# A change to a kernel

A Trainium2 kernel in raw Bass. Each change is traced through the code before it is run; then its result is given, and at the end why.

## The inputs

From the reference program:

~~~python
D_MODEL = 2048
BATCH = 1
SEQ = 512
DEPTH = 1
DEC_BATCH = 8
DEC_SEQ = 8
PAST_LEN = 2048
PAGE_SIZE = 128
ATT_WIDTH = D_MODEL // 2
SSM_WIDTH = D_MODEL - ATT_WIDTH
HEAD_DIM = 128
N_ATT_HEADS = ATT_WIDTH // HEAD_DIM
SSM_GROUP = 16
N_SSM_GROUPS = SSM_WIDTH // SSM_GROUP
SSM_STATE = 64
D_FF = 4 * D_MODEL
Q_BLOCK = 128
ALPHA = (2 * DEPTH) ** 0.25
BETA = (8 * DEPTH) ** -0.25
LN_EPS = 1e-5
N_MOD = 6
IN_COLS = 3 * ATT_WIDTH + N_ATT_HEADS + SSM_WIDTH
SCALE = HEAD_DIM ** -0.5
FORGET_BIAS_LO = 2.0
FORGET_BIAS_HI = 10.0
kernel_name = "fox_s5_parallel_heads_deepnorm_adaln_step"
~~~

The reference program's inputs, by name, type and shape:

~~~text
x_prompt: float32 [1, 512, 2048]
x_sample: float32 [8, 8, 2048]
c_prompt: float32 [1, 2048]
c_sample: float32 [8, 2048]
cache_k: float32 [1, 160, 128, 8, 128]
cache_v: float32 [1, 160, 128, 8, 128]
cache_logf: float32 [1, 160, 128, 8]
state_ssm_re: float32 [1, 8, 64, 64]
state_ssm_im: float32 [1, 8, 64, 64]
page_table: int32 [8, 16]
w_ada: float32 [1, 2048, 12288]
b_ada: float32 [1, 12288]
w_in: float32 [1, 2048, 4104]
b_f: float32 [1, 8]
w_o: float32 [1, 2048, 2048]
a_re: float32 [1, 64, 64]
a_im: float32 [1, 64, 64]
log_dt: float32 [1, 64]
b_re: float32 [1, 64, 64, 16]
b_im: float32 [1, 64, 64, 16]
c_re: float32 [1, 64, 16, 64]
c_im: float32 [1, 64, 16, 64]
d_skip: float32 [1, 64, 16]
w_glu: float32 [1, 64, 16, 32]
b_glu: float32 [1, 64, 32]
ln1_g: float32 [1, 2048]
ln1_b: float32 [1, 2048]
w_up: float32 [1, 2048, 8192]
w_down: float32 [1, 8192, 2048]
ln2_g: float32 [1, 2048]
ln2_b: float32 [1, 2048]
~~~

## The kernel

This version passes the check below. Parts that the changes do not touch are left out, as marked.

~~~python
import math
from contextlib import ExitStack
import concourse.bass as bass
from concourse import mybir
ALU = mybir.AluOpType
ACT = mybir.ActivationFunctionType
AX = mybir.AxisListType
F32 = mybir.dt.float32
F32R = mybir.dt.float32r
I32 = mybir.dt.int32
P = 128
D = 2048
KC = D // P
SEQ = 512
NB = 8
NQ = 8
NS = NB * NQ
NT = SEQ // P
TILES = NT + 1
H = 8
DH = 128
AW = H * DH
# ... lines 23 to 45 left out
NR = 3
NW = 3
# ... lines 48 to 61 left out
def program(nc, a, o):
    with ExitStack() as ctx:
        base = 16512
        end = 229368
        def at(name, shape, off, dt=F32):
            n = 4
            for s in shape[1:]:
                n *= s
            assert base + off + n <= end, (name, base + off + n, end)
# ... lines 71 to 77 stand in the diff
                  "s_done": ("p_s", 32), "n_acc": ("p_acc", 8), "n_ev": ("p_n", 32), "mx": ("lf_w", 1),
                  "d_const": ("hsel", 1), "totl": ("lf_e", 1), "offs": ("f_acc", 1), "D": ("lg", 1),
                  "D_out": ("v_out", 64), "exp": ("p_T", 32), "pt_t": ("p_t", 32), "pt_ev": ("kout", 8),
                  "o_n": ("kturn", 8), "o_T": ("tokT", 3), "o_ev": ("lfT", 1), "z2": ("lfo", 1),
                  "mix_hi": ("X_re", 16), "mix_lo": ("X_im", 16), "mix_lo_v": ("silu", 1), "x1": ("X_t", 16), "r_hi": ("X_T", 16),
# ... lines 83 to 87 left out
        def B(name):
            return REUSED[name][1] if name in REUSED else 0
        def S(name):
            if name in REUSED:
                name = REUSED[name][0]
            if name not in sems:
                sems[name] = ctx.enter_context(nc.semaphore(name))
            return sems[name]
# ... lines 96 to 104 left out
        ident = const("ident", [P, P])
        diag = const("diag", [P, P])
        scT = const("scT", [P, KC, 32])
        later = const("later", [P, P])
        modT = const("modT", [P, NMOD * KC, 1 + NB])
        badaT = const("badaT", [P, NMOD * KC])
# ... lines 111 to 116 left out
        nfc = const("nfc", [H, SEQ + NS])
# ... lines 118 to 124 left out
        SL = GK * CW * 4
# ... lines 126 to 129 left out
        X0 = W0 + (NR + 2 * NW + 3) * SL
        xhi = at("xhi", [P, KC, SEQ], X0, F32R)
        xlo = at("xlo", [P, KC, SEQ], X0 + 32768, F32R)
        xsm = at("xsm", [P, KC, 2 * NS], X0 + 65536, F32R)
        R0 = X0 + 73728
        ps = [ctx.enter_context(nc.psum_tensor(f"ps{i}", [P, 512], F32)) for i in range(8)]
# ... lines 136 to 150 left out
        qT = at("qT", [P, H, SEQ], R0)
        kT = at("kT", [P, H, SEQ], R0 + 16384)
# ... lines 153 to 158 left out
        fcum = at("fcum", [H, SEQ + NS], R0 + 60160)
# ... lines 160 to 167 left out
        PJ = [("k", AW, 0), ("k", AW + CW, 1), ("q", 0, 0), ("q", CW, 1),
              ("v", 2 * AW, 0), ("v", 2 * AW + CW, 1), ("u", 3 * AW + H, 0), ("u", 3 * AW + H + CW, 1)]
        NGC = KC // GK
        def tile_rows(t):
            return P if t < NT else NS
        def split_act(e, g, gl, first, hid):
            e.wait_ge(S(f"raw_full{gl % NR}"), 16 * (g // NR) + 16)
            if not first:
                e.wait_ge(S("w_used"), g - NW + 1)
            nc.scalar.activation(whi[gl % NW][:, :, :], raw[gl % NR][:, :, :], ACT.Copy).then_inc(S("w_hi"), 1)
        def split_dve(e, g, gl):
            e.wait_ge(S("w_hi"), g + 1)
            nc.vector.tensor_tensor(wlo[gl % NW][:, :, :], raw[gl % NR][:, :, :],
                                    whi[gl % NW][:, :, :].bitcast(F32), ALU.subtract).then_inc(S("w_lo"), 1)
# ... lines 182 to 186 left out
        def pe_chunk(e, c, g0, gl0, kinds, nk, hi, lo, sm, free, after=None, need=None, close=True, end=None):
            for gi in range(nk // GK if end is None else end):
                e.wait_ge(S("w_lo"), g0 + gi + 1)
                hw, lw = whi[(gl0 + gi) % NW], wlo[(gl0 + gi) % NW]
                for k2 in range(GK):
                    k = gi * GK + k2
                    for t in range(TILES):
                        if need is not None and t in (0, NT):
                            need(k, t)
                        if k == 0 and free is not None:
                            free(e, t)
                        acc = ps[bank(t, c)]
                        st, en = k == 0, close and k == nk - 1
                        if t < NT and kinds == "w":
                            n = slice(t * P, t * P + P)
                            nc.tensor.matmul(acc[:, :], hw[:, k2, n], hi[:, k, :], start=st, stop=False)
                            nc.tensor.matmul(acc[:, :], hw[:, k2, n], lo[:, k, :], start=False, stop=False)
                            mm = nc.tensor.matmul(acc[:, :], lw[:, k2, n], hi[:, k, :], start=False, stop=en)
                        elif t < NT:
                            n = slice(t * P, t * P + P)
                            nc.tensor.matmul(acc[:, :], hi[:, k, n], hw[:, k2, :], start=st, stop=False)
                            nc.tensor.matmul(acc[:, :], lo[:, k, n], hw[:, k2, :], start=False, stop=False)
                            mm = nc.tensor.matmul(acc[:, :], hi[:, k, n], lw[:, k2, :], start=False, stop=en)
                        else:
                            nc.tensor.matmul(acc[:, :], sm[:, k, :], hw[:, k2, :], start=st, stop=False)
                            mm = nc.tensor.matmul(acc[:, :], sm[:, k, :], lw[:, k2, :], start=False, stop=en)
                            if k2 == GK - 1:
                                mm.then_inc(S("w_used"), 1)
                        if en and t < NT:
                            mm.then_inc(S(f"acc{t}"), 1)
                if after is not None:
                    after(g0 + gi)
        def norm_dve(e, own, name, src, t, wait, rnd=0, dst=None, st=None):
# ... lines 220 to 267 left out
        def turn_keep(e, t):
            for i, (tt, q) in enumerate(GROUPS):
# ... lines 270 to 277 left out
                nc.scalar.activation(dst, src, ACT.Copy).then_inc(S("a_val"), 1)
        def modulate(e, own, j):
# ... lines 280 to 293 left out
            for k in (4 * j + 1, 4 * j + 3):
                e.wait_ge(S("m_hi"), k + j + 1)
                nc.vector.tensor_tensor(xlo[:, k, :], xv[:, k, :], xhi[:, k, :].bitcast(F32),
                                        ALU.subtract).then_inc(S("m_low"), 1)
            e.wait_ge(S("m_hi"), 5 * j + 5)
            nc.vector.tensor_tensor(xsm[:, ks, NS:2 * NS], xsv[:, ks, :], xsm[:, ks, 0:NS].bitcast(F32),
                                    ALU.subtract).then_inc(S("m_low"), 1)
        def modulate_high(e, j):
            for k in range(4 * j, 4 * j + 4):
                e.wait_ge(S("m_val"), k + j + 1)
                nc.scalar.activation(xhi[:, k, :], xv[:, k, :], ACT.Copy).then_inc(S("m_hi"), 1)
            e.wait_ge(S("m_val"), 5 * j + 5)
            ks = slice(4 * j, 4 * j + 4)
            nc.scalar.activation(xsm[:, ks, 0:NS], xsv[:, ks, :], ACT.Copy).then_inc(S("m_hi"), 1)
        def modulate_low(e, k):
            e.wait_ge(S("m_hi"), k + k // 4 + 1)
            nc.gpsimd.tensor_tensor(xlo[:, k, :], xv[:, k, :], xhi[:, k, :].bitcast(F32),
                                    ALU.subtract).then_inc(S("m_lo"), 1)
# ... lines 312 to 345 left out
        def turn_act(e, name, i):
            e.wait_ge(S(name + "_val"), NGR + i + 1)
            nc.scalar.activation(turn_dst(i, 0), turn_src(i), ACT.Copy).then_inc(S(name + "_hi"), 1)
        def turn_pool(e, name, i):
            e.wait_ge(S(name + "_hi"), i + 1)
            nc.gpsimd.tensor_tensor(turn_dst(i, 1), turn_src(i), turn_dst(i, 0).bitcast(F32),
                                    ALU.subtract).then_inc(S(name + "_lo"), 1)
# ... lines 353 to 403 left out
        def ada_event_pe(e, ev):
            kind, m = ev
            i = gate_index(m)
            if kind == "turn":
# ... lines 408 to 412 left out
                for b in range(4):
                    mm = nc.tensor.transpose(ps[7][:, b * P:b * P + P], gpart[m % 2][:, b * P:b * P + P], ident[:, :])
# ... lines 415 to 417 left out
            for b in range(4):
                mm = nc.tensor.transpose(ps[7][0:1 + NB, b * P:b * P + P], modT[:, 4 * m + b, :], ident[:, :])
            mm.then_inc(S("gate_acc"), 1)
        def ada_slot(e, x):
# ... lines 422 to 426 left out
            for q in (2 * ph, 2 * ph + 1):
                g = (n - ADA1) * NGC + q
                e.wait_ge(S(f"adb_full{g % 3}"), ADB0[g % 3] + 16 * (g // 3) + 16)
                for k2 in range(GK):
                    k = q * GK + k2
                    j = k % 4
                    mm = nc.tensor.matmul(ps[5 + n % 2][32 * j:32 * j + 32, :], scT[:, k, :], adr[g % 3][:, k2, :],
                                          start=k < 4, stop=k >= KC - 4)
                mm.then_inc(S("ada_used"), 1)
            ev = ada_events(x)
            if ev:
                ada_event_pe(e, ev)
# ... lines 439 to 446 stand in the diff
        psum_ = at("psum_", [P, 4 * H], X0 + 61568)
# ... lines 448 to 453 stand in the diff
            e.wait_ge(S("w_used"), NGT)
            for i, src in enumerate([qs_d, o["k_sample"][0].rearrange("b q h d -> (b q) (h d)"), us_d]):
# ... lines 456 to 479 left out
                e.dma_start(U[s * GC:s * GC + GC, :, :], u_d.rearrange("(g c) s j -> s c g j", c=GC)[s]).then_inc(
                    S("U_in"), 16)
# ... lines 482 to 492 stand in the diff
            e.wait_ge(S("lfo"), 1)
            e.dma_start(o["logf_prompt"][0, 0].rearrange("(t p) h -> p t h", p=P), lfo[:, 0:NT, :]).then_inc(
                S("lf_out"), 16)
            e.dma_start(o["logf_sample"][0].rearrange("b q h -> (b q) h"), lfo[0:NS, NT, :]).then_inc(S("lf_out"), 16)
# ... lines 497 to 503 stand in the diff
            e.wait_ge(S("k_out1"), 32)
            e.wait_ge(S("bt_in"), 32)
            e.wait_ge(S("gain"), 1)
            sh = [P, GP, GC]
            kr, ki = (prm[:, i, :].unsqueeze(2).to_broadcast(sh) for i in (12, 13))
            for (dst, x1, x2, op) in ((0, 0, 1, ALU.subtract), (1, 1, 0, ALU.add)):
# ... lines 510 to 518 left out
            for i in range(2):
                done = ("Y_re", "Y_im")[i]
                for k in range(2):
                    gs = slice(GH * k, GH * k + GH)
                    sh = [P, GH, T + 1, GC]
                    pr, pi = (P9[:, :, x, gs].rearrange("p t g -> p g t").unsqueeze(3).to_broadcast(sh)
                              for x in (0, 1))
                    cr, ci = (cc[:, x, gs, :].unsqueeze(2).to_broadcast(sh) for x in (0, 1))
# ... lines 527 to 529 left out
                    nc.gpsimd.tensor_tensor(y, y, ytmp[:, :, :, :], (ALU.add, ALU.subtract)[i]).then_inc(S(done), 1)
                    e.wait_ge(S(done), k + 1)
        def p_pe(e):
# ... lines 533 to 537 left out
            for i in range(3):
                for b in range(8):
                    mm = nc.tensor.transpose(ps[2 + i][:, b * 64:b * 64 + 64], tok[:, i, b * P:b * P + P],
                                             ident[0:64, 0:64])
                mm.then_inc(S("tokT"), 1)
            e.wait_ge(S("prm_in"), 96)
            e.wait_ge(S("eye16"), 1)
            for i in range(2):
                nc.tensor.transpose(ps[0][:, i * 32:i * 32 + 32], prmr[:, i, :], ident[0:GP, 0:GP])
            nc.tensor.matmul(ps[0][:, 64:128], ones[:, :], ldi[:, :], start=True, stop=True)
            nc.tensor.transpose(ps[0][0:32, 256:288], d32i[:, :], ident[0:GP, 0:GP])
            for i in range(2):
                mm = nc.tensor.transpose(ps[0][:, 128 + 8 * i:136 + 8 * i], bgi[:, i, :, :].rearrange("k r e -> k (r e)"),
                                    ident[0:8, 0:8])
            mm.then_inc(S("prm_T"), 1)
            e.wait_ge(S("fcum"), 1)
            for t in range(NT):
                nc.tensor.transpose(ps[5][:, t * H:t * H + H], logf[:, t * P:t * P + P], ident[0:H, 0:H])
            nc.tensor.transpose(ps[5][0:NS, NT * H:NT * H + H], logf[:, SEQ:], ident[0:H, 0:H]).then_inc(S("lfT"), 1)
            for n in range(2 * NT):
                t, hh = n // 2, n % 2
                if n >= 2:
                    e.wait_ge(S("kout"), n - 1)
                for b in range(4):
                    mm = nc.tensor.transpose(ps[6 + n % 2][:, b * P:b * P + P],
                                             kT[:, 4 * hh + b, t * P:t * P + P], ident[:, :])
                mm.then_inc(S("kturn"), 1)
# ... lines 565 to 571 stand in the diff
                for i in range(NT):
# ... lines 573 to 581 stand in the diff
                    e.wait_ge(S("p_n"), n + 1)
                    if n >= 2:
                        e.wait_ge(S("p_T"), n - 1)
                    for k in range(i + 1):
                        mm = nc.tensor.transpose(ps[4 + i % 2][:, k * P:k * P + P], pb[h % 2][:, i, k * P:k * P + P],
                                                 ident[:, :])
                    mm.then_inc(S("p_t"), 1)
            def values(h):
# ... lines 590 to 594 left out
                for k in range(NT):
                    mm = nc.tensor.matmul(ps[6 + h % 2][:, k * P:SEQ], vtok[:, k, h * DH:h * DH + DH],
                                          pT[h % 2][:, k, k * P:SEQ], start=k == 0, stop=k == NT - 1,
                                          skip_group_check=True)
                mm.then_inc(S("p_acc"), 1)
            scores(0)
            for h in range(H):
                if h + 1 < H:
                    scores(h + 1)
# ... lines 604 to 609 stand in the diff
                        mm.then_inc(S("c_T"), 1)
                values(h)
        def p_dve(e):
            own = owns["dve"]
            ada_ready(e)
            for i, dst in enumerate([qTs, kTs]):
                e.wait_ge(S("tokT"), i + 1)
                nc.vector.tensor_scalar(dst[:, :, :], ps[2 + i][:, :].rearrange("p (b n) -> p b n", b=8),
                                        SCALE if i == 0 else 1.0, None, ALU.mult).then_inc(S("tok_ev"), 1)
            e.wait_ge(S("tokT"), 3)
# ... lines 620 to 622 left out
            own(nc.vector.tensor_copy(lfo[:, 0:NT, :], ps[5][:, 0:NT * H].rearrange("p (t h) -> p t h", h=H)))
            nc.vector.tensor_copy(lfo[0:NS, NT, :], ps[5][0:NS, NT * H:NT * H + H]).then_inc(S("lfo"), 1)
            e.wait_ge(S("csum_out0"), 64)
# ... lines 626 to 633 stand in the diff
                    e.wait_ge(S("p_s"), n + 1)
                    d = ps[i][:, i * P:i * P + P]
                    own(nc.vector.tensor_tensor(d, d, diag[:, :], ALU.add))
                    nc.vector.tensor_reduce(pmx[:, n:n + 1], ps[i][:, 0:(i + 1) * P], AX.X, ALU.max,
                                            negate=True).then_inc(S("p_mx"), 1)
            def inverses(h):
                for n in range(4 * h, 4 * h + NT):
                    e.wait_ge(S("p_exp"), n + 1)
# ... lines 642 to 662 stand in the diff
                    e.wait_ge(S("p_t"), 4 * (h - 1))
                for i in tiles:
                    n = 4 * h + i
# ... lines 666 to 675 left out
            def turned(h, tiles):
                for i in tiles:
                    n = 4 * h + i
                    e.wait_ge(S("p_t"), n + 1)
                    nc.scalar.activation(pT[h % 2][:, 0:i + 1, i * P:i * P + P],
                                         ps[4 + i % 2][:, 0:(i + 1) * P].rearrange("p (k n) -> p k n", n=P),
                                         ACT.Copy).then_inc(S("p_T"), 1)
            exps(0, range(NT))
            shares(0)
            for h in range(H):
# ... lines 686 to 701 left out
                nc.scalar.activation(qT[:, h, :], ps[6 + h % 2][:, :], ACT.Copy).then_inc(S("p_o"), 1)
# ... lines 703 to 728 left out
        cc = at("cc", [P, 2, GP, GC], W0 + 115200)
# ... lines 730 to 759 left out
        def s_sp(e):
# ... lines 761 to 766 left out
            e.dma_start(kpad_d.rearrange("g c w -> (g c) w").rearrange("(p x) w -> p x w", p=P)[:, :, 0:112],
                        zt[:, :, :]).then_inc(S("k_out"), 16)
# ... lines 769 to 771 left out
            e.wait_ge(S("k_out"), 32)
# ... lines 773 to 819 left out
        def s_pe(e):
# ... lines 821 to 858 left out
            for b in range(8):
                if b >= 2:
                    e.wait_ge(S("K_ev"), b - 1)
                for q in range(4):
# ... lines 863 to 866 left out
                    nc.tensor.matmul(acc[0:32, q * P:q * P + GC], dd[:, gp, :], eye16[:, :], start=False, stop=False,
                                     skip_group_check=True)
# ... lines 869 to 940 left out
        def x_part(e, own, b):
# ... lines 942 to 954 left out
            nc.vector.tensor_tensor(xr_, xr_, xtmp[:, :, :, :], ALU.subtract).then_inc(S("X_re"), 1)
# ... lines 956 to 983 left out
        def prm_exp(e, own):
            e.wait_ge(S("prm_ev"), 1)
            exp_to(own, LDT, LDT)
            own(V.tensor_tensor(ARD, ARE, LDT, ALU.mult))
            own(V.tensor_tensor(ANG, AIM, LDT, ALU.mult))
            exp_to(own, MAG, ARD)
        def prm_angle(e, own):
            own(V.tensor_scalar(K0, ANG, 1.0 / (2.0 * math.pi), MAGIC, ALU.mult, ALU.add))
            own(V.tensor_scalar(K0, K0, -MAGIC, None, ALU.add))
            own(V.scalar_tensor_tensor(RED, K0, -TP1, ANG, ALU.mult, ALU.add))
            own(V.scalar_tensor_tensor(RED, K0, -TP2, RED, ALU.mult, ALU.add))
            own(V.scalar_tensor_tensor(RED, K0, -TP3, RED, ALU.mult, ALU.add))
            own(V.tensor_scalar(RED, RED, 0.25, None, ALU.mult))
            own(V.tensor_tensor(T1, RED, RED, ALU.mult))
            series(own, SIN, T1, [math.factorial(2 * k + 1) * (-1.0) ** k for k in (4, 3, 2, 1)])
            own(V.scalar_tensor_tensor(SIN, SIN, 1.0, RED, ALU.add, ALU.mult))
            series(own, COS, T1, [-math.factorial(2 * k) * (-1.0) ** k for k in (5, 4, 3, 2, 1)])
            for k in range(2):
                own(V.tensor_scalar(COS, COS, -2.0, 2.0, ALU.mult, ALU.add))
                own(V.tensor_tensor(T1, SIN, SIN, ALU.mult))
                own(V.tensor_tensor(SIN, SIN, COS, ALU.mult))
                own(V.tensor_scalar(COS, T1, 2.0, None, ALU.mult))
            own(V.tensor_scalar(COS, COS, -1.0, 1.0, ALU.mult, ALU.add))
# ... lines 1007 to 1033 left out
        def s_dve(e):
# ... lines 1035 to 1053 left out
            V.tensor_tensor(dd[:, :, :], ident[0:32, 0:32].unsqueeze(1).to_broadcast(dsh),
                            d32[:, :].unsqueeze(2).to_broadcast(dsh), ALU.mult).then_inc(S("s_prm"), 1)
# ... lines 1056 to 1105 left out
            e.wait_ge(S("k_out"), 32)
# ... lines 1107 to 1122 left out
            V.tensor_tensor(pre[:, :, :], offs[:, :].unsqueeze(2).to_broadcast([P, H, PAGE]), pre[:, :, :],
                            ALU.subtract).then_inc(S("D"), 1)
# ... lines 1125 to 1132 left out
        def s_act(e):
            p_done(e)
            e.wait_ge(S("Kbd"), 1)
            def state_inputs(b):
                e.wait_ge(S("s_acc"), b + 1)
                nc.scalar.activation(Sj[:, :, :, 2 * b:2 * b + 2].rearrange("p j i q -> p q i j"),
                                     ps[b % 2][:, 0:4 * NJ].rearrange("p (q i j) -> p q i j", q=2, i=2),
                                     ACT.Copy).then_inc(S("S_ev"), 1)
            for b in range(NX):
# ... lines 1142 to 1144 left out
                nc.scalar.activation(XT[b % 2][:, :, :], ps[6 + b % 2][:, :].rearrange("p (q n) -> p q n", q=4),
                                     ACT.Copy).then_inc(S("X_T"), 1)
# ... lines 1147 to 1149 left out
            for b in range(8):
                e.wait_ge(S("K_acc"), b + 1)
                nc.scalar.activation(Kst[:, 4 * b:4 * b + 4, :], ps[4 + b % 2][0:32, :].rearrange(
                    "p (q w) -> p q w", q=4), ACT.Copy).then_inc(S("K_ev"), 1)
            e.wait_ge(S("hs"), 1)
            e.wait_ge(S("K_acc"), 8)
            e.wait_ge(S("k_out"), 32)
            e.wait_ge(S("s_acc"), NX)
            nc.scalar.activation(Hd[:, 1, :, 0:NCH], Hst[:, 0:NCH, 1, :].rearrange("p j g -> p g j"),
                                 ACT.Copy).then_inc(S("Hd"), 1)
# ... lines 1160 to 1261 left out
        def bias(e, b):
# ... lines 1263 to 1275 left out
            lo = slice(32, 32 + H)
            nc.gpsimd.tensor_tensor(dhl[lo, :], draw[lo, :], dhl[lo, :].bitcast(F32), ALU.subtract).then_inc(
                S("d_lo"), 1)
        def d_pe(e):
# ... lines 1280 to 1324 left out
            def values(b, xs):
# ... lines 1326 to 1332 left out
                def turn_p(k):
# ... lines 1334 to 1337 left out
                    nc.tensor.transpose(ps[PTB[m % 2]][0:rows, 0:P], sc[b % 2][:, k * P:k * P + rows],
                                        ident[:, :]).then_inc(S("pt_t"), 1)
# ... lines 1340 to 1377 left out
        def kt_evac(e, i, odd):
            if i >= 2:
                e.wait_ge(S("s_done"), B("s_done") + i - 1)
            for h in range(odd, H, 2):
# ... lines 1382 to 1384 left out
                else:
                    nc.scalar.activation(KT[i % 2][:, h, :], ps[KTB[h % 4]][:, :], ACT.Copy).then_inc(S("kt_a"), 1)
        def d_act(e):
# ... lines 1388 to 1390 left out
            for i in range(NG):
# ... lines 1392 to 1397 left out
                nc.scalar.activation(sc[b % 2][:, i % KG * 512:i % KG * 512 + 512], ps[3 + i % 2][:, :],
                                     ACT.Copy).then_inc(S("s_cp"), 1)
# ... lines 1400 to 1488 left out
        WO = [("o", 8 + n, 64 + 8 * n, 8, n) for n in range(4)]
# ... lines 1490 to 1541 left out
        def stream(e, split, chunks, evac, after=None):
            todo = []
            for ch in chunks:
                for g in range(ch[2], ch[2] + ch[3]):
                    if todo and todo[0][2] + todo[0][3] + LAG - 1 <= g:
                        evac(todo.pop(0))
                    split(g)
                    if after is not None:
                        after(g)
                todo.append(ch)
            if after is not None:
                return todo
            for ch in todo:
                evac(ch)
        def last_high(e, x):
            e.wait_ge(S(f"raw_full{(FG + x) % NR}"), 16 * ((FG + x) // NR) + 16)
            e.wait_ge(S("w_used"), FUSED[x])
            nc.scalar.activation(FHI[x][:, :, :], raw[(FG + x) % NR][:, :, :], ACT.Copy).then_inc(S("w_hi"), 1)
        def last_low(e, x):
            e.wait_ge(S("w_hi"), FG + FS.index(x) + 1)
            nc.vector.tensor_tensor(FLO[x][:, :, :], raw[(FG + x) % NR][:, :, :], FHI[x][:, :, :].bitcast(F32),
                                    ALU.subtract).then_inc(S("w_lo"), 1)
        def up_chunk(f):
            return next(ch[1] for ch in FN if ch[0] == "up" and ch[4] == f)
        def row_src(t):
            return slice(t * P, t * P + tile_rows(t))
        def f_pool(e):
            own = owns["pool"]
            d_done(e)
            def rows_in(n):
                if n >= 2:
                    e.wait_ge(S("o_row"), n - 1)
                cs = slice(n * CW, n * CW + CW)
                for t in range(TILES):
                    src = x_p[t * P:t * P + P, cs] if t < NT else x_s[:, cs]
# ... lines 1577 to 1584 stand in the diff
                rows_in(n)
            e.wait_ge(S("o_row"), 3)
            e.dma_start(grow[:, :], a["ln1_g"].to_broadcast([P, D])).then_inc(S("gb_in"), 16)
            e.dma_start(brow[0][:, :], a["ln1_b"][:, 0:D // 2].to_broadcast([P, D // 2])).then_inc(S("gb_in"), 16)
# ... lines 1589 to 1594 left out
            def last_rows():
                e.wait_ge(S("w_used"), UP_END)
                e.dma_start(g2row[0][:, :], gate_prompt(1, slice(0, D))).then_inc(S("last_in"), 16)
                e.dma_start(g2row[1][0:NS, :], gate_sample(1, slice(0, D))).then_inc(S("last_in"), 16)
                e.dma_start(grow2[:, :], a["ln2_g"].to_broadcast([P, D])).then_inc(S("last_in"), 16)
                e.dma_start(brow2[:, :], a["ln2_b"].to_broadcast([P, D])).then_inc(S("last_in"), 16)
# ... lines 1601 to 1610 left out
            for f in range(NF):
                if f == NF - 1:
                    last_rows()
                for i, t in enumerate(RT):
                    e.wait_ge(S("r_hi"), B("r_hi") + 4 * f + i + 1)
                    nc.gpsimd.tensor_tensor(rlo[f % 2][:, t, :], rv[f % 2][:, t, :],
                                            rhi[f % 2][:, t, :].bitcast(F32), ALU.subtract).then_inc(S("r_lo"), 1)
            x1_rows(2)
            x1_rows(3)
        def mix_part(i, lo):
            if i < 4:
                ks = slice(4 * i, 4 * i + 4)
                dst = (xhi, xlo)[lo][:, ks, :]
                if i < 2:
                    return dst, qT[:, ks, :]
                return (dst.rearrange("p k (j t) -> p k j t", t=T),
                        zr[:, 4 * i - 8:4 * i - 4, :, 0:NCH].rearrange("p k t j -> p k j t"))
            dst = xsm[:, 8 * i - 32:8 * i - 24, lo * NS:lo * NS + NS]
# ... lines 1629 to 1631 left out
        def mix_high(e, parts):
            for i in parts:
                dst, src = mix_part(i, 0)
                nc.scalar.activation(dst, src, ACT.Copy).then_inc(S("mix_hi"), 1)
        def mix_low(e, eng, parts, done):
            for i in parts:
                e.wait_ge(S("mix_hi"), B("mix_hi") + i + 1)
# ... lines 1639 to 1646 stand in the diff
            def split(g):
                split_act(e, g, g, False, None)
            def sample_low(ch):
                _, c, g0, ng, n = ch
                e.wait_ge(S("w_used"), g0 + ng)
                nc.scalar.activation(yt[0:NS, NT, n * CW:n * CW + CW], ps[bank(4, c)][64:128, :],
                                     ACT.Copy).then_inc(S("half"), 1)
            def evac_o(ch):
                _, c, g0, ng, n = ch
                if n < 3:
                    e.wait_ge(S("w_used"), g0 + ng)
                if n == 0:
                    mix_ready(e)
                if n < 3:
                    sample_low(ch)
            stream(e, split, WO, evac_o)
            norm2_act(e, 0, 1)
            norm2_act(e, 0, 2)
            for t in range(TILES):
                if t == 2:
                    sample_low(WO[3])
# ... lines 1668 to 1678 left out
                if t < NW:
                    split(FN[0][2] + t)
                if t + 1 < TILES:
                    norm2_act(e, t + 1, 2)
            def evac_f(ch):
                kind, c, g0, ng, x = ch
                e.wait_ge(S("w_used"), g0 + ng)
                if kind == "down":
                    e.wait_ge(S("csm_used"), 4 * x[0] + x[1])
                    nc.scalar.activation(csm[:, :], ps[bank(4, c)][64:128, :], ACT.Copy).then_inc(S("half"), 1)
# ... lines 1689 to 1696 left out
                def high(i):
                    e.wait_ge(S("r_sq"), B("r_sq") + 4 * f + i + 1)
                    nc.scalar.activation(rhi[f % 2][:, RT[i], :], rv[f % 2][:, RT[i], :],
                                         ACT.Copy).then_inc(S("r_hi"), 1)
                relu(RT[0])
                nc.scalar.activation(csu[:, :], ps[bank(4, c)][64:128, :], ACT.Copy).then_inc(S("half"), 1)
# ... lines 1703 to 1709 left out
            def split_f(g):
                if g in TURN_AT:
                    f = TURN_AT[g]
                    e.wait_ge(S("rs_T"), f + 1)
                    nc.scalar.activation(rsm[f % 2][:, :, 0:NS], ps[bank(0, up_chunk(f))][:, 0:4 * NS].rearrange(
                        "p (k n) -> p k n", k=4), ACT.Copy).then_inc(S("rs_hi"), 1)
                if g >= FN[0][2] + NW:
                    split(g)
            rest = stream(e, split_f, FN[:-4], evac_f, lambda g: None)
# ... lines 1719 to 1723 left out
            for i, t in enumerate(FT):
                if t == NT:
                    for n in range(4):
# ... lines 1727 to 1730 left out
                            e.wait_ge(S("csf_used"), n - 1)
                        nc.scalar.activation((csm, csu)[n % 2][:, :], ps[fin_bank(t, n)][64:128, :],
                                             ACT.Copy).then_inc(S("csf"), 1)
# ... lines 1734 to 1745 stand in the diff
                acc = ps[bank(t, c)]
                for gi in range(ng - NW, ng):
                    if t == 0:
                        e.wait_ge(S("w_lo"), g0 + gi + 1)
                    hw, lw = whi[(g0 + gi) % NW], wlo[(g0 + gi) % NW]
                    for k2 in range(GK):
                        k = gi * GK + k2
                        if t < NT:
                            r = slice(t * P, t * P + P)
                            nc.tensor.matmul(acc[:, :], xhi[:, k, r], hw[:, k2, :], start=False, stop=False)
                            nc.tensor.matmul(acc[:, :], xlo[:, k, r], hw[:, k2, :], start=False, stop=False)
                            mm = nc.tensor.matmul(acc[:, :], xhi[:, k, r], lw[:, k2, :], start=False,
                                                  stop=k == KC - 1)
                        else:
                            nc.tensor.matmul(acc[:, :], xsm[:, k, :], hw[:, k2, :], start=False, stop=False)
                            mm = nc.tensor.matmul(acc[:, :], xsm[:, k, :], lw[:, k2, :], start=False,
                                                  stop=k == KC - 1)
                    if t == NT:
                        mm.then_inc(S("w_used"), 1)
# ... lines 1765 to 1784 left out
            for kind, c, g0, ng, x in FN[:-4]:
# ... lines 1786 to 1792 left out
                if kind == "up":
                    pe_chunk(e, c, g0, g0, "w", KC, xhi, xlo, xsm, free_f, after, turned if x == 0 else None)
                else:
                    def need(k, t, f=x[0]):
# ... lines 1797 to 1800 left out
                    pe_chunk(e, c, g0, g0, "x", 4, rhi[i], rlo[i], rsm[i], free_f, after, need, c != OPEN)
# ... lines 1802 to 1806 left out
            for i, t in enumerate(FT):
                for n in range(4):
# ... lines 1809 to 1811 left out
                    for k in range(4):
# ... lines 1813 to 1817 left out
                        if t < NT:
                            r = slice(t * P, t * P + P)
# ... lines 1820 to 1824 left out
                            mm = nc.tensor.matmul(acc[:, :], rsm[i2][:, k, :], lw, start=False, stop=en)
                    mm.then_inc(S("fin_acc"), 1)
        def f_dve(e):
# ... lines 1828 to 1836 stand in the diff
                own(V.reciprocal(soft[0:r, 6:7], soft[0:r, 6:7]))
                V.scalar_tensor_tensor(soft[0:r, 7:8], soft[0:r, 4:5], -1.0, soft[0:r, 6:7], ALU.mult,
                                       ALU.mult).then_inc(S("a_nb"), 1)
            def first_ln(t):
# ... lines 1841 to 1848 left out
                own(V.scalar_tensor_tensor(y, y, mv[0:r, 0:1], grow[0:r, :], ALU.subtract, ALU.mult))
# ... lines 1850 to 1863 left out
                if 0 < t <= NW:
                    split(FN[0][2] + t - 1)
            def evac_o(ch):
                _, c, g0, ng, n = ch
                cs = slice(n * CW, n * CW + CW)
                e.wait_ge(S(f"row_in{n % 2}"), 112 * (n // 2) + 112)
                mix_ready(e)
                for t in (3, 4, 0, 1, 2) if n < 3 else range(TILES):
# ... lines 1872 to 1883 left out
                    ins = V.bn_stats(stats5[0:tile_rows(t), t, n, :], y)
                    if n == 3:
                        own(ins)
# ... lines 1887 to 1893 stand in the diff
            e.wait_ge(S("a_turn"), 2 * NGR)
            def evac_f(ch):
                kind, c, g0, ng, x = ch
# ... lines 1897 to 1914 left out
                cs = slice(n * CW, n * CW + CW)
# ... lines 1916 to 1933 left out
            def split_f(g):
                if g in TURN_AT:
                    f = TURN_AT[g]
                    e.wait_ge(S("rs_hi"), f + 1)
                    V.tensor_tensor(rsm[f % 2][:, :, NS:], ps[bank(0, up_chunk(f))][:, 0:4 * NS].rearrange(
                        "p (k n) -> p k n", k=4), rsm[f % 2][:, :, 0:NS].bitcast(F32), ALU.subtract).then_inc(
# ... lines 1940 to 1996 left out
        def _(e):
            e.dma_start(crow[0:1, :], a["c_prompt"]).then_inc(S("c_in"), 16)
            e.dma_start(crow[1:1 + NB, :], a["c_sample"]).then_inc(S("c_in"), 16)
            e.dma_start(badar[:, :], a["b_ada"].rearrange("o (k p) -> (o k) p", p=P)).then_inc(S("bada_in"), 16)
            e.dma_start(bf[:, :], a["b_f"].rearrange("o h -> h o")).then_inc(S("bf_in"), 16)
# ... lines 2002 to 2038 left out
        def _(e):
# ... lines 2040 to 2047 left out
            e.dma_start(wfr[:, :, :], win[:, 3 * AW:3 * AW + H].rearrange("(k p) h -> p k h", p=P)).then_inc(
# ... lines 2049 to 2076 left out
            nc.gpsimd.tensor_tensor(wfl[:, :, 0:H], wfr[:, :, :], wfh[:, :, 0:H].bitcast(F32),
                                    ALU.subtract).then_inc(S("wf"), 1)
# ... lines 2079 to 2124 left out
        def _(e):
# ... lines 2126 to 2129 left out
            for n in range(ADA1):
# ... lines 2131 to 2133 left out
                nc.scalar.activation(gpart[n % 2][:, :], ps[n % 2][:, :], ACT.Copy).then_inc(S("ada_g"), 1)
# ... lines 2135 to 2146 left out
            nc.scalar.activation(fcum[:, :], fcum[:, :], ACT.Exp, scale=-1.0).then_inc(S("lf_e"), 1)
            e.wait_ge(S("lf_w"), 1)
            nc.scalar.activation(lf2[:, :], lf1[:, :], ACT.Ln).then_inc(S("lf_l"), 1)
            NGT = len(PJ) * NGC
            e.wait_ge(S("fcum"), 1)
            for g in range(NGT + LAG):
                if g >= 6 and (g - 6) % 4 == 0:
                    n = ADA1 + (g - 6) // 4
                    e.wait_ge(S("ada_used"), NGC * (n + 1))
                    nc.scalar.activation(gpart[n % 2][:, :], ps[5 + n % 2][:, :], ACT.Copy).then_inc(S("ada_g"), 1)
                if g >= NGC + LAG - 1 and (g - LAG + 1) % NGC == 0:
                    c = (g - LAG + 1) // NGC - 1
                    kind, _, half = PJ[c]
                    e.wait_ge(S("w_used"), NGC * (c + 1))
                    if c >= 2:
                        e.wait_ge(S(f"csum_out{c % 2}"), 16 * (c // 2))
                    nc.scalar.activation(csum[c % 2][:, :], ps[bank(4, c)][64:128, :], ACT.Copy).then_inc(S("half"), 1)
# ... lines 2164 to 2174 left out
        def _(e):
# ... lines 2176 to 2179 left out
            e.wait_ge(S("bada_in"), 16)
# ... lines 2181 to 2220 left out
            for c, (kind, _, _) in enumerate(PJ):
                def free(e, t, c=c):
                    if c:
                        e.wait_ge(S("csum" if t == 4 else f"out{t}"), c)
# ... lines 2225 to 2233 left out
        def _(e):
# ... lines 2235 to 2263 left out
            e.wait_ge(S("bf_in"), 16)
            own(nc.vector.tensor_scalar(logf[:, 0:SEQ], ps[6][0:H, :], bf[:, 0:1], None, ALU.add))
            own(nc.vector.tensor_scalar(logf[:, SEQ:], ps[7][0:H, 0:NS], bf[:, 0:1], None, ALU.add))
            nc.vector.tensor_tensor(logf[:, SEQ:], logf[:, SEQ:], ps[7][0:H, NS:2 * NS], ALU.add).then_inc(S("lg"), 1)
            own(nc.vector.tensor_copy(lf3[:, 0:1], logf[:, 0:1]))
            e.wait_ge(S("lf_e"), 1)
            nc.vector.tensor_scalar(lf1[:, :], fcum[:, :], 1.0, None, ALU.add).then_inc(S("lf_w"), 1)
# ... lines 2271 to 2278 left out
            nc.vector.tensor_scalar(nfc[:, :], fcum[:, :], -1.0, None, ALU.mult).then_inc(S("fcum"), 1)
            NGT = len(PJ) * NGC
# ... lines 2281 to 2322 left out
~~~

## The check

Each version is built for the chip and then run in the instruction-level simulator with its race detector on. The run must end, and the outputs must be finite and agree with the reference within bounds. A version can fail by a data race, a semaphore race, a deadlock, NaN or inf, wrong values, a read of memory that it has not written, or a refusal by the build. The simulator fills memory that was never written with NaN and refuses most reads of bytes that still belong to an earlier tile.

## Change 1, to the kernel above

~~~diff
--- before.py
+++ after.py
@@ -71,7 +71,7 @@
             return nc.alloc_sbuf_tensor_at(name, shape, dt, offset=base + off)
         REUSED = {"page0": ("ada_full0", 176), "page1": ("ada_full1", 176), "page2": ("ada_full2", 176),
                   "page3": ("adb_full0", 864), "page4": ("c_raw", 256), "page5": ("c_in", 32),
-                  "page6": ("bada_in", 16), "page7": ("adb_full1", 848), "page8": ("bf_in", 16),
+                  "page6": ("bada_in", 16), "page7": ("adb_full1", 848), "page8": ("bf_in", 48),
                   "page9": ("U_in", 128), "page10": ("prm_in", 160), "page11": ("bt_in", 32),
                   "kt_a": ("ada_g", 24), "kt_v": ("ada_m", 24), "kturn_d": ("ada_t", 24),
                   "page_used": ("ada_used", 192), "s_cp": ("p_exp", 32), "s_mx": ("p_mx", 32),
@@ -439,8 +439,10 @@
         tok = at("tok", [64, 3, AW], X0)
         usb = at("usb", [P, 8, NQ, NB], X0 + 12288)
         lfo = at("lfo", [P, TILES, H], X0 + 14336)
-        kout = [at(f"kout{i}", [P, AW], X0 + 16384 + 4096 * i) for i in range(2)]
-        hsel = at("hsel", [H, H, P], X0 + 24576)
+        kout = [at(f"kout{i}", [P, AW], X0 + (16384, 20480, 63872, 67968)[i]) for i in range(NT)]
+        hsel = at("hsel", [40, H, P], X0 + 24576, F32R)
+        nraw = at("nraw", [40, SEQ], X0 + 45056)
+        nhl = at("nhl", [40, SEQ], X0 + 61824, F32R)
         pb = [at(f"pb{i}", [P, 4, 512], X0 + 28672 + 8192 * i) for i in range(2)]
         pT = [at(f"pT{i}", [P, 4, 512], X0 + 45056 + 8192 * i) for i in range(2)]
         pmx = at("pmx", [P, 4 * H], X0 + 61440)
@@ -448,6 +450,10 @@
         prc = at("prc", [P, 4 * H], X0 + 61696)
         NGT = len(PJ) * NGC
         def p_sp(e):
+            e.wait_ge(S("w_used"), NGT)
+            e.wait_ge(S("fcum"), 1)
+            for r in (0, 32):
+                e.dma_start(nraw[r:r + H, :], nfc[:, 0:SEQ]).then_inc(S("bf_in"), 16)
             ada_ready(e)
             e.wait_ge(S("csum_out0"), 64)
             e.wait_ge(S("csum_out1"), 64)
@@ -482,11 +488,20 @@
         def p_pool(e):
             own = owns["pool"]
             e.wait_ge(S("w_used"), NGT)
-            nc.gpsimd.tensor_copy(hsel[:, :, :], ident[0:H, 0:H].unsqueeze(2).to_broadcast([H, H, P])).then_inc(
-                S("hsel"), 1)
+            own(nc.gpsimd.memset(nhl[:, :].bitcast(F32), 0.0))
+            own(nc.gpsimd.memset(hsel[:, :, :].bitcast(F32), 0.0))
+            for r in (0, 32):
+                own(nc.gpsimd.tensor_copy(hsel[r:r + H, :, :],
+                                          ident[r:r + H, r:r + H].unsqueeze(2).to_broadcast([H, H, P])))
             ada_ready(e)
             nc.gpsimd.tensor_tensor(eye16[:, :], ident[0:32, 0:16], ident[0:32, 16:32], ALU.add).then_inc(
                 S("eye16"), 1)
+            e.wait_ge(S("bf_in"), 48)
+            lo = slice(32, 32 + H)
+            own(nc.gpsimd.tensor_copy(nhl[0:H, :], nraw[0:H, :]))
+            own(nc.gpsimd.tensor_copy(nhl[lo, :], nraw[lo, :]))
+            nc.gpsimd.tensor_tensor(nhl[lo, :], nraw[lo, :], nhl[lo, :].bitcast(F32), ALU.subtract).then_inc(
+                S("hsel"), 1)
             e.wait_ge(S("usb"), 1)
             for k in range(8):
                 e.dma_start(u_d[k * P:k * P + P, :, NCH:NJ], usb[:, k, :, :]).then_inc(S("usb_out"), 16)
@@ -497,7 +512,7 @@
             for t in range(NT):
                 e.wait_ge(S("kout"), 2 * t + 2)
                 e.dma_start(o["k_prompt"][0, 0, t * P:t * P + P].rearrange("s h d -> s (h d)"),
-                            kout[t % 2][:, :]).then_inc(S(f"k_out{t % 2}"), 16)
+                            kout[t][:, :]).then_inc(S(f"k_out{t % 2}"), 16)
             e.wait_ge(S("lf_out"), 32)
             e.wait_ge(S("usb_out"), 128)
             e.wait_ge(S("k_out0"), 32)
@@ -565,7 +580,6 @@
             e.wait_ge(S("hsel"), 1)
             e.wait_ge(S("tok_ev"), 2)
             e.wait_ge(S("usb"), 1)
-            e.wait_ge(S("kout"), 2 * NT)
             e.wait_ge(S("lfo"), 1)
             e.wait_ge(S("prm_ev"), 1)
             def scores(h):
@@ -573,9 +587,9 @@
                     w = (i + 1) * P
                     if h >= 1:
                         e.wait_ge(S("p_exp"), 4 * (h - 1) + i + 1)
-                    nc.tensor.matmul(ps[i][:, 0:w], qT[:, h, i * P:i * P + P], kT[:, h, 0:w], start=True, stop=False)
-                    nc.tensor.matmul(ps[i][:, 0:w], hsel[:, h, :], nfc[:, 0:w], start=False, stop=True).then_inc(
-                        S("p_s"), 1)
+                    nc.tensor.matmul(ps[i][:, 0:w], hsel[:, h, :], nhl[:, 0:w], start=True, stop=True)
+                    nc.tensor.matmul(ps[i][:, 0:w], qT[:, h, i * P:i * P + P], kT[:, h, 0:w], start=False, stop=True,
+                                     skip_group_check=True).then_inc(S("p_s"), 1)
             def turn(h):
                 for i in range(NT):
                     n = 4 * h + i
@@ -604,6 +618,7 @@
                 turn(h)
                 if h == 0:
                     e.wait_ge(S("c_raw"), 256)
+                    e.wait_ge(S("kout"), 2 * NT)
                     for i in range(2):
                         for k in range(4):
                             mm = nc.tensor.transpose(ps[6 + i][:, k * P:k * P + P], craw[:, i, k, :], ident[:, :])
@@ -626,8 +641,6 @@
             e.wait_ge(S("csum_out1"), 64)
             e.wait_ge(S("ust_out"), 128)
             prm_rows(e)
-            prm_exp(e, own)
-            prm_angle(e, own)
             def maxima(h):
                 for i in range(NT):
                     n = 4 * h + i
@@ -642,21 +655,22 @@
                     nc.vector.reciprocal(prc[:, n:n + 1], psum_[:, n:n + 1]).then_inc(S("p_sum"), 1)
             maxima(0)
             inverses(0)
+            prm_exp(e, own)
             for h in range(H):
                 if h + 1 < H:
                     maxima(h + 1)
                     inverses(h + 1)
                 if h == 0:
+                    prm_angle(e, own)
+                if h == 1:
                     prm_gain(e, own)
-                if h == 1:
+                if h == 2:
                     prm_powers(e, own)
         def p_act(e):
             for n in range(2 * NT):
                 t, hh = n // 2, n % 2
                 e.wait_ge(S("kturn"), n + 1)
-                if t >= 2:
-                    e.wait_ge(S(f"k_out{t % 2}"), 16)
-                nc.scalar.activation(kout[t % 2][:, hh * 512:hh * 512 + 512], ps[6 + n % 2][:, :], ACT.Copy).then_inc(
+                nc.scalar.activation(kout[t][:, hh * 512:hh * 512 + 512], ps[6 + n % 2][:, :], ACT.Copy).then_inc(
                     S("kout"), 1)
             def exps(h, tiles):
                 if h >= 2:
@@ -1577,8 +1591,7 @@
                     e.dma_start(xr[n % 2][t][0:tile_rows(t), :], src).then_inc(S(f"row_in{n % 2}"), 16)
                 e.dma_start(gr[n % 2][0][:, :], gate_prompt(0, cs)).then_inc(S(f"row_in{n % 2}"), 16)
                 e.dma_start(gr[n % 2][1][0:NS, :], gate_sample(0, cs)).then_inc(S(f"row_in{n % 2}"), 16)
-            mix_low(e, nc.gpsimd, (2, 3, 5), "mix_lo")
-            mix_ready(e)
+            e.wait_ge(S("mix_lo_v"), B("mix_lo_v") + 6)
             rows_in(0)
             e.dma_start(brow[1][:, :], a["ln1_b"][:, D // 2:].to_broadcast([P, D // 2])).then_inc(S("gb_in"), 16)
             for n in range(1, 4):
@@ -1639,8 +1652,7 @@
                 dst, src = mix_part(i, 1)
                 eng.tensor_tensor(dst, src, mix_part(i, 0)[0].bitcast(F32), ALU.subtract).then_inc(S(done), 1)
         def mix_ready(e):
-            e.wait_ge(S("mix_lo"), B("mix_lo") + 3)
-            e.wait_ge(S("mix_lo_v"), B("mix_lo_v") + 3)
+            e.wait_ge(S("mix_lo_v"), B("mix_lo_v") + 6)
         def f_act(e):
             d_done(e)
             mix_high(e, (4, 5))
@@ -1734,12 +1746,14 @@
                 norm_act(e, "a", i, 3)
         def f_pe(e):
             d_done(e)
-            e.wait_ge(S("mix_hi"), B("mix_hi") + 6)
-            mix_ready(e)
+            def mixed(k, t):
+                if k % 4 == 0 and (t == 0 or k == 0):
+                    e.wait_ge(S("mix_lo_v"), B("mix_lo_v") + (1 if t == 0 else 3) + (2 + k // 4 if k else 0))
             def free(e, t, c=0):
                 e.wait_ge(S("csum" if t == 4 else f"out{t}"), c - 1 if t < 3 else c)
             for _, c, g0, ng, n in WO[:3]:
-                pe_chunk(e, c, g0, g0, "x", KC, xhi, xlo, xsm, lambda e, t, c=c: free(e, t, c))
+                pe_chunk(e, c, g0, g0, "x", KC, xhi, xlo, xsm, lambda e, t, c=c: free(e, t, c),
+                         need=mixed if n == 0 else None)
             _, c, g0, ng, n = WO[3]
             pe_chunk(e, c, g0, g0, "x", KC, xhi, xlo, xsm, lambda e, t, c=c: free(e, t, c), end=ng - NW)
             for t in range(TILES):
@@ -1828,9 +1842,16 @@
             own = owns["dve"]
             V = nc.vector
             d_done(e)
-            mix_low(e, nc.vector, (0, 1, 4), "mix_lo_v")
             def split(g):
                 split_dve(e, g, g)
+            mix_low(e, nc.vector, (0, 4, 5), "mix_lo_v")
+            split(WO[0][2])
+            mix_low(e, nc.vector, (1,), "mix_lo_v")
+            split(WO[0][2] + 1)
+            mix_low(e, nc.vector, (2, 3), "mix_lo_v")
+            def split_o(g):
+                if g >= WO[0][2] + 2:
+                    split(g)
             def second_scale(t):
                 r = tile_rows(t)
                 e.wait_ge(S("a_std"), TILES + 2 * t + 2)
@@ -1887,7 +1908,7 @@
                         first_ln(t)
                 if n < 3:
                     ins.then_inc(S("o_row"), 1)
-            stream(e, split, WO, evac_o)
+            stream(e, split_o, WO, evac_o)
             second_scale(TILES - 1)
             turn_rows(e, own, "a", 3)
             e.wait_ge(S("x1_out"), 16 * TILES)
~~~

### Trace

1. Hunks in order.
 - REUSED: `page8` base moves from 16 to 48 on `bf_in`.
 - Layout: four `kout` tiles; `hsel` becomes [40, H, P] F32R; new `nraw` and `nhl`.
 - `p_sp`: two DMAs from `nfc` to `nraw`, on `bf_in`.
 - `p_pool`: memsets, selector, high/low split, later `hsel` increment; `k_prompt` DMA reads `kout[t]`.
 - `p_pe`: `kout` wait moved; bias matmul first, in F32R.
 - `p_dve`: `prm_exp`, `prm_angle`, `prm_gain`, `prm_powers` each move later.
 - `p_act`: `k_out` waits gone.
 - `f_pool`, `mix_ready`, `f_pe`, `f_dve`: all low mixes on DVE, finer PE waits.

2. Bytes relative to X0.
 - `hsel` is 8*128*4 = 4096, so 24576..28672, where `pb[0]` begins.
 - `nraw` is 2048, 45056..47104, inside `pT[0]`.
 - `nhl` is 61824..63872; `prc` ends at 61696+128 = 61824.
 - `kout[2]` is 63872..67968 and `kout[3]` 67968..72064, below R0 at 73728.

 Does `nraw` under `pT[0]` race? `pT` is written by ACT after `p_t`, which follows `p_s`, and PE issues no score before `e.wait_ge(S("hsel"), 1)`. That increment is Pool's last `nraw` reader. Ordered.

3. Does anything printed overlap the two new `kout` tiles? `cc` is at W0 + 115200. A WO chunk has 8 groups for KC = 16, so GK = 2, SL = 4096 with CW = 512, and X0 = W0 + 12*4096 = W0 + 49152. `cc` therefore starts at X0 + 66048 and, with GP = 32 and GC = 16, spans 4096 bytes, inside both tiles. In `p_pool` the coefficient block follows `e.wait_ge(S("k_out0"), 32)` and `e.wait_ge(S("k_out1"), 32)`. Tiles 0 and 2 give `k_out0` 32, tiles 1 and 3 give `k_out1` 32, so all four stores have landed by then. The overlap is harmless if that block is where `cc` is first written; its body, and the places of `prm`, `bt` and `P9`, are left out.

4. First writes into the old x region. Pool's memsets follow `e.wait_ge(S("w_used"), NGT)`. The `nraw` DMAs follow the same wait and `fcum` 1, which is incremented by the DVE instruction that writes `nfc`. PE completes matmuls in order, and `w_used` sits on the last one of each group, so xhi, xlo and xsm are finished with. `kout` is written after `kturn`, later still on PE.

5. `bf_in` counts. The first load gives 16. DVE's wait for 16 precedes `logf`, hence `fcum`, hence the new DMAs, so only the first load can meet it. Pool waits for 48 = 16 + 32, the full sum of all three, so no partial count passes. `page8` starts at 48, matching. `hsel` still gets one increment, so `d_const` at base 1 stands.

6. Pool sequence.
 - Zero `nhl`; zero `hsel`; copy rows 0..7 and 32..39 of the identity blocks.
 - Copy `nraw` to `nhl[0:8]` and to `nhl[32:40]`; then rows 32..39 become raw minus rounded.

 Each step except the last is wrapped in `own`, and the last increments `hsel`. Rows 8..31 are zero in both operands, so no unwritten byte enters the K = 40 product. The unused rows of `nraw` are never read. Starts 0 and 32 keep all operands of one instruction on the same partitions, and nothing here touches PSUM. High plus low times an exact 1 restores the bias closely.

7. Bias first in PSUM. The `hsel` matmul has `start=True` over `0:w`, and the `qT`/`kT` matmul adds over the same columns with `start=False`. By the Trainium skill's PSUM page, the first clears the bank's bits and sets those columns, and the second accumulates. The early `stop=True` has no hardware effect by that page. Both F32R operands are F32R tiles, and their nonzero values are last written by F32R outputs; zero is exact. At h ≥ 1 PE still waits for `p_exp`.

8. The removed waits. `kout` was single per parity; now t = 0..3 each have a tile, so ACT has nothing to overwrite. Banks 6 and 7: the transposes of turn n wait for `kout` n-1, and the `craw` transposes now follow `e.wait_ge(S("kout"), 2 * NT)`. `scores` uses banks 0..3 and `turn` 4..5; neither meets ACT's reads of 6 and 7. `tok_ev`, `usb`, `lfo` and `prm_ev` waits remain for banks 0 to 5.

9. DVE reorder: can it block? Order now: maxima(0), inverses(0), prm_exp; h=0: head 1, angle; h=1: head 2, gain; h=2: head 3, powers. The dependency order exp, angle, gain, powers is kept. `prm_exp` waits for `prm_ev`, and PE too passes `prm_ev` before scores(0), so it is met already. Pool waits for `gain` later, and no printed score instruction waits on Pool's coefficients. If `prm_gain` carried the evacuation that values(0) needs, head 2 would never come; its body is left out, and its name and `gain` point to parameters only.

10. Mix counts on DVE: parts 0, 4, 5 give B+1, 2, 3; part 1 gives 4; parts 2, 3 give 5, 6. PE at n == 0:
 - k=0, t=0 waits 1 (part 0).
 - k=0, t=4 waits 3 (both xsm halves).
 - k=4 waits 1+3 = 4 (part 1).
 - k=8 waits 5 (part 2).
 - k=12 waits 6 (part 3).

 All agree. The dropped `mix_hi` wait is carried through DVE, which waits for `mix_hi` i+1 before each low part. Part 5 needs `mix_hi` 6, reached by ACT's `mix_high(e, (4, 5))` ahead of its splits, so no cycle.

11. Weight splits: DVE splits group 64, mixes part 1, splits 65, mixes 2 and 3, and the stream resumes at 66 through `split_o`. PE needs `w_lo` 65 before its first matmul, 66 for gi=1, 67 for gi=2 (k=4). ACT's group 67 waits for `w_used` 65, given by PE's group 64, which needs only parts 0, 4, 5. No cycle. No group is split twice or missed.

12. Does wlo writing now precede reads of mix sources? Formerly Pool read parts 2, 3 and 5 while DVE split with no wait on them, so wlo had to be apart from those sources; part 1 reads `qT` at R0, beyond the W slots. Pool's `rows_in` waits for 6, and so does every `mix_ready` user. No printed wait on `mix_lo` remains. A later reuse of `silu` or `X_im` would sit in left-out lines.

13. Weighing: no fault follows from printed lines. The riskiest access is `cc` on top of `kout[2]` and `kout[3]`, with `e.wait_ge(S("k_out0"), 32)` and `e.wait_ge(S("k_out1"), 32)` closing it. What remains is unseen placement in X0+61824..72064, where a race would show first. The forecast is a pass.

Verdict before the run: it passes the check (chance of passing: 76 in 100).

### Result

The version failed with a data race.

~~~text
RaceCondition: Single-core race (core 0)
WRITE(cc_151) without proper synchronization with prior op READ(kout2_113) that updates k_out0 to 32, but this WRITE only waited on k_out0 >= 0. The prior op is SDMA packets on SWDGE queue 0 (qPoolDynamic) engines 0,1,2,3,4,5,6,7,8,9,10,11,12,13,14,15 (#38 on engine 0).
Prior Instruction I-5600 :  PL DMACopy wait:S[kout]>=6 out=[dt.float32@out_k_prompt_set+262144:[[1024, 128], [1, 1024]]] in=[dt.float32@kout2_113_set:[[1024, 128], [1, 1024]]] queue=qPoolDynamic mode=Copy oob_is_err=True cce_op=AluOpType.bypass single_packet=False ant_dge_precooked=False  update:S[k_out0]+=16
Current Instruction I-6432 : ACT Activation wait:S[c_T]>=1 out=[dt.float32@cc_151_set:[[1024, 128], [1, 512]]] in=[dt.float32@ps6_set:[[512, 128], [1, 512]], 0, 1, 0] func=ActivationFunctionType.Copy  update:S[cc]++1
~~~

## Trying a fix

The message sets ACT's `cc` write (I-6432, after `c_T` 1) against Pool's store I-5600, t = 2: it waits `kout` 6, and output offset 262144 is 2*128*1024. The change put `kout[2]` at X0+63872..67968 and `kout[3]` up to 72064. `cc` spans X0+66048..70144, over both. Step 3 rested on Pool's `k_out` waits, but ACT writes `cc` earlier. The new `kout` 8 wait on PE proves only that the tiles were filled, not that the stores have read them. This repair orders both halves after all stores: `k_out0` 32 covers t = 0 and 2, `k_out1` 32 covers t = 1 and 3. PE's wait before the `craw` transposes carries this through `c_T`, and through head 2's `p_s` to DVE's gain and powers.

~~~diff
--- before.py
+++ after.py
@@ -620,4 +620,6 @@
                     e.wait_ge(S("c_raw"), 256)
                     e.wait_ge(S("kout"), 2 * NT)
+                    e.wait_ge(S("k_out0"), 32)
+                    e.wait_ge(S("k_out1"), 32)
                     for i in range(2):
                         for k in range(4):
~~~

ACT's first `cc` write follows `c_T`, which now follows all four stores. Each count of 32 is the full sum of two stores, so no partial completion passes. Pool reaches the stores without needing `c_T`; its `usb`, `lfo` and `kout` waits are fed before this PE point, so no cycle forms. Space is unchanged. The remaining risk is another tile over the new `kout` bytes, written by left-out lines before `c_T`, or a hidden fault in the later mix reordering. Chance of passing: 80 in 100.

The patched version read memory that it had not written, or went out of bounds.

~~~text
RuntimeError: Attempt to read data for sbuf tensor nhl_117 (id: 73) accessed memory that's potentially conflicting with
  - bb_149 (line 71, 
~~~

### A second try, on top of the first

The first fault is gone: the run names neither `cc` nor `kout2`; another that it hid now shows. A read of `nhl` meets bytes already given to `bb`. The change put `nhl` at X0+61824..63872, and PE's bias matmul reads it for every head, last in `scores(7)`. `bb` is unprinted; likely it is what Pool's coefficient block writes from the `bt` load and the gains, 4096 bytes ending where `cc` starts, so X0+61952..66048. That block waits for stores, `bt_in` and `gain`, which DVE gives at h == 1, with heads still to score. A repair must hold the block until the last bias read: `p_s` 4 * H = 32, four increments a head. Moving `nhl` is riskier, since the block's store waits suggest its outputs reuse `usb`, `lfo` and `kout`.

~~~diff
--- before.py
+++ after.py
@@ -520,4 +520,5 @@
             e.wait_ge(S("bt_in"), 32)
             e.wait_ge(S("gain"), 1)
+            e.wait_ge(S("p_s"), 4 * H)
             sh = [P, GP, GC]
             kr, ki = (prm[:, i, :].unsqueeze(2).to_broadcast(sh) for i in (12, 13))
~~~

PE's `p_s` increment sits on the matmul after the bias matmul, so 32 means that no `nhl` read is left. The alias `s_done` has base 32, so the count agrees. No printed attention wait needs Pool's coefficients, so PE can reach 32. The risks are a left-out wait that does, an unprinted writer of `bb` other than this block, and another parameter tile over `nhl` or a later fault in the mixes. Chance of passing: 77 in 100.

The patched version passed the check.

The pass bears out both waits together; the first alone failed, the second alone was not run, and the patched version was not run on a chip. The `p_s` wait cures the `nhl` fault at its likely source: the writer and span of `bb` are guesses at left-out lines. Pool's coefficient block gives up its overlap with the remaining heads. The first wait holds PE as well; ACT, before its left-out `cc` write, is the narrower place.

## Why change 1 failed

A compute engine may overwrite a DMA's source only after the DMA's completion: by the Trainium skill's DMA page, the completion semaphore is the ordering available. Before the change, `kout` lay clear of `cc`, at X0 + 16384 to 24576. The same rule for a compute reader decides the second fault: `nhl` must outlive the last bias matmul. That operand used to be `nfc`.

A chip could be harmed (not run): the store could send `cc` values to `k_prompt`.

The trace in hindsight. Step 3 computed the overlap correctly, then called it harmless "if that block is where `cc` is first written", meaning the Pool block. That condition was never tested. The printed Pool lines show `cc` being read: `cr, ci = (cc[:, x, gs, :]...`.

The writer could be inferred. PE transposes `craw` into banks 6 and 7, two by 512 columns, and `cc` holds 2*32*16 = 1024 floats per partition. The skill says that GpSimd cannot access PSUM, so ACT or DVE had to empty those banks, and Pool's two `k_out` waits order neither engine. `values(0)` reuses bank 6 directly afterwards, so that evacuation likely comes early.

Step 8's "nothing to overwrite" holds only for `kout` over `kout`. It missed that another buffer is written at the same address.

Step 13 named the riskiest access but credited it with waits held by the wrong engine. Its warning about unseen placement in X0+61824..72064 held for `nhl` too. Step 3 had asked about printed overlaps with the two new `kout` tiles, not about how long `nhl` must live.

To carry over. When a buffer moves onto the address of another, find the engine that first writes the other and require that engine itself to be ordered after every last reader of the moved buffer: the completion of any DMA, and the last compute read. A later DMA packet in the same ring has its write ordered after an earlier packet's read without such a wait. A completion wait on a later consumer does not protect it.
